# A change to a kernel

A Trainium2 kernel in Tile for eight cores. Each change is traced through the code before it is run; then its result is given, and at the end why.

## The inputs

From the reference program:

~~~python
D_MODEL = 4096
BATCH = 1
SEQ = 256
DEPTH = 1
GLA_HEADS = 8
GLA_DK = 128
GLA_DV = 256
GLA_QK_WIDTH = GLA_HEADS * GLA_DK
GLA_V_WIDTH = GLA_HEADS * GLA_DV
GLA_DECAY_RANK = 16
GLA_GATE_NORMALIZER = 16.0
GLA_LOG_DECAY_MIN = -1.0
GLA_CHUNK = 64
SWA_Q_HEADS = 32
SWA_KV_HEADS = 8
SWA_HEAD_DIM = 64
SWA_WINDOW = 128
SWA_Q_WIDTH = SWA_Q_HEADS * SWA_HEAD_DIM
SWA_KV_WIDTH = SWA_KV_HEADS * SWA_HEAD_DIM
IN_SPLITS = (GLA_QK_WIDTH, GLA_QK_WIDTH, GLA_V_WIDTH, GLA_V_WIDTH, GLA_DECAY_RANK,
             SWA_Q_WIDTH, SWA_KV_WIDTH, SWA_KV_WIDTH, SWA_Q_WIDTH, D_MODEL, D_MODEL)
IN_WIDTH = sum(IN_SPLITS)
RMS_EPS = 1e-6
kernel_name = "gla_swa_sink_gated_hybrid"
_drawn_inputs = setup_float32
def setup_float32(seed: int = 0) -> dict:
    key = jax.random.key(0)
    ks = jax.random.split(key, 13)
    f32 = jnp.float32
    x = jax.random.normal(ks[0], (BATCH, SEQ, D_MODEL), f32)
    norm_gains = 1.0 + 0.02 * jax.random.normal(ks[1], (DEPTH, D_MODEL), f32)
    w_in = jax.random.normal(ks[2], (DEPTH, D_MODEL, IN_WIDTH), f32) * D_MODEL ** -0.5
    b_gates = 0.1 * jax.random.normal(ks[3], (DEPTH, 2, D_MODEL), f32)
    w_decay_up = jax.random.normal(ks[4], (DEPTH, GLA_DECAY_RANK, GLA_QK_WIDTH), f32) * GLA_DECAY_RANK ** -0.5
    b_decay = 0.1 * jax.random.normal(ks[5], (DEPTH, GLA_QK_WIDTH), f32)
    gla_norm_gains = 1.0 + 0.02 * jax.random.normal(ks[6], (DEPTH, GLA_DV), f32)
    sinks = 0.5 * jax.random.normal(ks[7], (DEPTH, SWA_Q_HEADS), f32)
    w_gla_out = jax.random.normal(ks[8], (DEPTH, GLA_V_WIDTH, D_MODEL), f32) * GLA_V_WIDTH ** -0.5
    w_swa_out = jax.random.normal(ks[9], (DEPTH, SWA_Q_WIDTH, D_MODEL), f32) * SWA_Q_WIDTH ** -0.5
    w_out = jax.random.normal(ks[10], (DEPTH, D_MODEL, D_MODEL), f32) * D_MODEL ** -0.5
    final_norm_gain = 1.0 + 0.02 * jax.random.normal(ks[11], (D_MODEL,), f32)
    return {"x": x, "norm_gains": norm_gains, "w_in": w_in, "b_gates": b_gates,
            "w_decay_up": w_decay_up, "b_decay": b_decay, "gla_norm_gains": gla_norm_gains,
            "sinks": sinks, "w_gla_out": w_gla_out, "w_swa_out": w_swa_out,
            "w_out": w_out, "final_norm_gain": final_norm_gain}
def setup_float32(seed=0):
    import zlib
    import numpy as np
    out = dict(_drawn_inputs(seed))
    spreads = {}
    factors = {'norm_gains': 3.466,
     'b_gates': 4.638,
     'b_decay': 4.143,
     'gla_norm_gains': 23.487,
     'sinks': 49.417,
     'final_norm_gain': 8.249}
    for name, (base, spread) in spreads.items():
        noise = np.random.default_rng([zlib.crc32(name.encode()), seed]).standard_normal(out[name].shape)
        drawn = base * np.exp(spread * noise) if base else spread * noise
        out[name] = __import__('jax').numpy.asarray(drawn.astype(out[name].dtype))
    for name, factor in factors.items():
        out[name] = (out[name] * factor).astype(out[name].dtype)
    return out
def setup_inputs():
    return {k: jnp.asarray(v).astype(jnp.bfloat16) for k, v in setup_float32(0).items()}
~~~

## The kernel

This version passes the check below. Parts that the changes do not touch are left out, as marked.

~~~python
from contextlib import ExitStack
import concourse.bass as bass
from concourse import mybir
from concourse.libnrt import get_dma_mask_from_physical, logical_to_physical_core_id, ArmIdentity, PhysicalAddress
from concourse.masks import make_identity
BF = mybir.dt.bfloat16
F32 = mybir.dt.float32
ACT = mybir.ActivationFunctionType
ALU = mybir.AluOpType
AX = mybir.AxisListType
ALL = ("core_a", "core_b", "hbm")
D = 4096
KT = 32
EPS = 1e-6
O_GQ, O_GK, O_GV, O_GG, O_GD = 0, 1024, 2048, 4096, 6144
O_SQ, O_SK, O_SV, O_SG, O_GA, O_GB = 6160, 8208, 8720, 9232, 11280, 15376
NEG = -3.0e38
def input_shard_spec():
    return {
        "b_gates": (None, None, ALL),
        "w_decay_up": (None, None, ALL),
        "b_decay": (None, ALL),
        "sinks": (None, ALL),
        "w_gla_out": (None, None, ALL),
        "w_swa_out": (None, None, ALL),
        "w_out": (None, None, ALL),
        "final_norm_gain": (ALL,),
    }
def send_to_rank0(tc, cc, sem, buf, first):
    for arm in tc.SwitchCoreId([mybir.EngineType.Pool], n=128):
        rank = arm.logical % 8
        base = arm.logical - rank
        root = logical_to_physical_core_id(base, arm.node_id_4)
        if rank == 0:
            peers = [logical_to_physical_core_id(base + r, arm.node_id_4) for r in range(1, 8)]
            n = sum(bin(get_dma_mask_from_physical(p, root)).count("1") for p in peers)
            if first:
                cc.wait_entry_barrier(synchronizes=[buf[:, 1:8, :]])
            cc.wait_inc(sem, n, acquire=[buf[:, 1:8, :]])
        else:
            to = PhysicalAddress.from_phys(root, node_id=arm.node_id_4)
            cc.remote_dma(buf[:, rank, :], buf[:, 0, :], remote_sem=sem, pid=to.pnc, routing_id=to.rid,
                          dma_engine_mask=get_dma_mask_from_physical(arm.pa.phys, root))
def swap_pair(tc, cc, sem, mine, qk):
    nc = tc.nc
    for arm in tc.SwitchCoreId([mybir.EngineType.Pool], n=128):
        odd = arm.logical % 2
        peer = logical_to_physical_core_id(arm.logical ^ 1, arm.node_id_4)
        to = PhysicalAddress.from_phys(peer, node_id=arm.node_id_4)
        mask = get_dma_mask_from_physical(arm.pa.phys, peer)
        cc.remote_dma(qk[:, odd, :], mine[:, 1 - odd, :], remote_sem=sem, pid=to.pnc, routing_id=to.rid, dma_engine_mask=mask)
        nc.gpsimd.tensor_copy(qk[:, odd, :], mine[:, odd, :])
        cc.wait_inc(sem, bin(get_dma_mask_from_physical(peer, arm.pa.phys)).count("1"), acquire=[qk[:, 1 - odd, :]])
def kernel(tc, ins, outs):
    nc = tc.nc
    PE = mybir.EngineType.PE
    x = ins["x"][0]
    xr = x.rearrange("(b p) d -> p b d", p=128)
    w = ins["w_in"][0].rearrange("(k p) n -> p k n", p=128)
    wga = ins["w_gla_out"][0].rearrange("(k p) n -> p k n", p=128)
    wsw = ins["w_swa_out"][0].rearrange("(k p) n -> p k n", p=128)
    wo = ins["w_out"][0].rearrange("(k p) n -> p k n", p=128)
    out = outs[0][0]
    ds = bass.ds
    with tc.sbuf_pool(name="c", bufs=1) as cp, tc.sbuf_pool(name="u", bufs=10) as up, \
            tc.psum_pool(name="acc", bufs=6) as ap, tc.psum_pool(name="tp", bufs=2) as tp:
        def C(name, shape, dt=F32):
            return cp.tile(shape, dt, name=name)
        es1 = ExitStack()
        es2 = ExitStack()
        wp = es1.enter_context(tc.sbuf_pool(name="w", bufs=1))
        def W(name, shape, dt=F32, bufs=1):
            return wp.tile(shape, dt, name=name, bufs=bufs)
        def acc(shape, dt=F32, name="acc"):
            return ap.tile(shape, dt, tag="acc", name=name)
        def tps(shape, dt=F32, name="tp"):
            return tp.tile(shape, dt, tag="tp", name=name)
        sqz = W("sqz", [128, 4, 256], BF)
        nc.vector.memset(sqz[:], 0.0)
        idb = C("idb", [128, 128], BF)
        make_identity(nc, idb[:])
        nc.scalar.preload_act_table_set("natural_log_exp_and_others")
        XC = [(2 * i, 2) for i in range(4)] + [(4 * i, 4) for i in range(2, 8)]
        xn = [wp.tile([128, 2, 128 * n], BF, tag=f"xn{n}", name="xn", bufs=4) for _, n in XC]
        def load_x(eng, i):
            k0, n = XC[i]
            eng.dma_start(out=xn[i][:], in_=xr[:, :, k0 * 128:(k0 + n) * 128])
        vec = W("vec", [32, 128], BF)
        nc.scalar.dma_start(out=vec[:], in_=ins["norm_gains"][0].rearrange("(a b) -> a b", b=128))
        load_x(nc.scalar, 0)
        load_x(nc.scalar, 1)
        load_x(nc.scalar, 2)
        load_x(nc.scalar, 3)
        pid = nc.sync.partition_id()
        pair_off = (pid % 2) * O_GK + (pid // 2) * 256
        def ld(t, k0, n, c0, width, off, mul, m=8):
            if off is None:
                src = w[:, k0:k0 + n, ds(pair_off, width)]
            else:
                src = w[:, k0:k0 + n, ds(pid * mul + off, width)] if mul else w[:, k0:k0 + n, off:off + width]
            issue(nc.sync.dma_start(out=t[:, k0 % m:k0 % m + n, c0:c0 + width], in_=src))
        loads = []
        def issue(ins, depth=4):
            loads.append(ins)
            if len(loads) > 31 + depth:
                tc.add_manual_dep(ins.ins, loads[-1 - depth].ins.name,
                                  mybir.DependencyInfo(mybir.DependencyClass.Sync, mybir.DependencyReason.DATA), reason="load depth")
        def unit(width, name, m=8):
            return up.tile([128, m, width], BF, tag="u", name=name)
        w1, wg = [], []
        for c in range(4):
            w1.append(unit(512, "w1"))
            if c % 2 == 0:
                wg.append(unit(256, "wg", 16))
        for i, (k0, n) in enumerate(XC):
            if i >= 4:
                load_x(nc.sync, i)
            ld(w1[k0 // 8], k0, n, 256, 256, O_SQ, 256)
            ld(w1[k0 // 8], k0, n, 0, 256, O_GV, 256)
            ld(wg[k0 // 16], k0, n, 0, 256, O_GG, 256, 16)
        w2 = []
        for c in range(4):
            t = unit(400, "w2")
            ld(t, 8 * c, 8, 0, 256, None, 0)
            ld(t, 8 * c, 8, 256, 64, O_SK, 64)
            ld(t, 8 * c, 8, 320, 64, O_SV, 64)
            ld(t, 8 * c, 8, 384, 16, O_GD, 0)
            w2.append(t)
        vec2 = W("vec2", [11, 128], BF)
        nc.gpsimd.dma_start(out=vec2[0:8, :], in_=ins["b_gates"][0].rearrange("g (a b) -> (g a) b", b=128))
        nc.gpsimd.dma_start(out=vec2[8:9, :], in_=ins["b_decay"][0:1, :])
        nc.gpsimd.dma_start(out=vec2[9:11, :], in_=ins["gla_norm_gains"][0].rearrange("(a b) -> a b", b=128))
        sinkb = W("sinkb", [128, 4], BF)
        nc.gpsimd.dma_start(out=sinkb[:], in_=ins["sinks"][0].partition_broadcast(128))
        wdu = W("wdu", [16, 128], BF)
        nc.gpsimd.dma_start(out=wdu[:], in_=ins["w_decay_up"][0])
        idf = W("idf", [128, 128], F32)
        nc.gpsimd.tensor_copy(idf[:], idb[:])
        onesf = W("onesf", [128, 128], F32)
        nc.gpsimd.memset(onesf[:], 1.0)
        mhalf = C("mhalf", [128, 2])
        nc.gpsimd.memset(mhalf[:], -0.5)
        epst = W("epst", [128, 1])
        nc.gpsimd.memset(epst[:], EPS)
        svz = W("svz", [128, 2, 2, 128], BF)
        nc.gpsimd.memset(svz[:], 0.0)
        kz = W("kz", [128, 4, 128], BF)
        nc.gpsimd.memset(kz[:], 0.0)
        onesn = W("onesn", [128, 128], BF)
        nc.gpsimd.memset(onesn[:], 1.0 / 256.0)
        maskA = W("maskA", [128, 128], F32)
        nc.gpsimd.affine_select(out=maskA[:], in_=onesf[:], pattern=[[1, 128]], compare_op=ALU.is_ge,
                                fill=0.0, base=0, channel_multiplier=-1)
        nc.gpsimd.memset(maskA[0:64, 64:128], 0.0)
        maskS = W("maskS", [128, 256], F32)
        nc.gpsimd.memset(maskS[:], 0.0)
        nc.gpsimd.affine_select(out=maskS[:, 0:128], in_=maskS[:, 0:128], pattern=[[1, 128]],
                                compare_op=ALU.is_gt, fill=NEG, base=0, channel_multiplier=-1)
        nc.gpsimd.affine_select(out=maskS[:, 128:256], in_=maskS[:, 128:256], pattern=[[-1, 128]],
                                compare_op=ALU.is_ge, fill=NEG, base=0, channel_multiplier=1)
        gfb = C("gfb", [128, 512], BF)
        nc.gpsimd.dma_start(out=gfb[:], in_=ins["final_norm_gain"][:].partition_broadcast(128))
        hT = C("hT", [128, KT, 256], BF)
        gnT = W("gnT", [128, 32], F32)
        vecT = W("vecT", [128, 11], F32)
        og_all = C("og_all", [128, 8, 1024], BF)
        sig = C("sig", [128, 8, 256], BF)
        mg_all = [C(f"mg_all{h}", [128, 8, 512], BF) for h in range(2)]
        S = {"kz": kz}
        qk = W("qk", [128, 2, 256])
        with tc.manual_schedule(engines={PE, mybir.EngineType.Activation, mybir.EngineType.SP}):
            with tc.collective(replica_groups=[list(range(8))], shared_outs=[qk[:], og_all[:], mg_all[0][:], mg_all[1][:]], sems=4) as cc:
                wps = tps([128, 128])
                for _ in range(22):
                    nc.tensor.matmul(wps[:], lhsT=sqz[:, 0, 0:128], rhs=sqz[:, 1, 0:128], start=True, stop=True)
                vps = tps([128, 32], BF)
                nc.tensor.transpose(vps[:], vec[:], idb[0:32, 0:32])
                nc.vector.tensor_copy(gnT[:], vps[:])
                stat = W("stat", [128, 2, len(XC)])
                junk = W("junk", [128, 512], BF)
                P_sq = acc([128, 2, 256])
                P_v = acc([128, 2, 256])
                P_g = acc([128, 2, 256])
                TU = [(i, k0, n) for i, (k0, n) in enumerate(XC)]
                def transposes(u):
                    i, k0, n = TU[u]
                    t = tps([128, n, 256], BF)
                    o = (k0 - XC[i][0]) * 128
                    for j in range(n):
                        for b in range(2):
                            nc.tensor.transpose(t[:, j, b * 128:(b + 1) * 128], xn[i][:, b, o + j * 128:o + (j + 1) * 128], idb[:])
                    nc.vector.tensor_tensor(out=hT[:, k0:k0 + n, :], in0=t[:],
                                            in1=gnT[:, k0:k0 + n].unsqueeze(2).to_broadcast([128, n, 256]), op=ALU.mult)
                def proj1(u):
                    _, k0, n = TU[u]
                    for k in range(k0, k0 + n):
                        t = w1[k // 8]
                        st, en = k == 0, k == KT - 1
                        for i in range(2):
                            nc.tensor.matmul(P_sq[:, i, :], lhsT=t[:, k % 8, 256 + i * 128:384 + i * 128], rhs=hT[:, k, :],
                                             start=st and i == 0, stop=en, skip_group_check=True)
                        for b in range(2):
                            nc.tensor.matmul(P_v[:, b, :], lhsT=hT[:, k, b * 128:(b + 1) * 128], rhs=t[:, k % 8, 0:256],
                                             start=st and b == 0, stop=en, skip_group_check=True)
                        for i in range(2):
                            nc.tensor.matmul(P_g[:, i, :], lhsT=wg[k // 16][:, k % 16, i * 128:(i + 1) * 128], rhs=hT[:, k, :],
                                             start=st and i == 0, stop=en, skip_group_check=True)
                for i, (k0, n) in enumerate(XC):
                    for b in range(2):
                        nc.scalar.activation(out=junk[:, 0:128 * n], in_=xn[i][:, b, :], func=ACT.Square, scale=1.0 / 64.0,
                                             accum_out=stat[:, b, i:i + 1])
                transposes(0)
                for u in range(len(TU)):
                    if u + 1 < len(TU):
                        transposes(u + 1)
                    proj1(u)
                wS = []
                for c in range(2):
                    t = unit(256, "wS", 16)
                    for k0 in (16 * c, 16 * c + 8):
                        ld(t, k0, 8, 0, 256, O_SG, 256, 16)
                    wS.append(t)
                wB = []
                for grp in range(2):
                    for c in range(4):
                        t = unit(512, "wB")
                        for k0 in (8 * c, 8 * c + 4):
                            ld(t, k0, 4, 0, 512, O_GA if grp == 0 else O_GB, 512)
                        wB.append(t)
                xo = C("xo", [128, 2, 512], BF)
                nc.sync.dma_start(out=xo[:], in_=xr[:, :, ds(pid * 512, 512)])
                ms = W("ms", [128, 2])
                for i in range(1, len(XC)):
                    nc.gpsimd.tensor_tensor(out=stat[:, :, 0], in0=stat[:, :, 0], in1=stat[:, :, i], op=ALU.add)
                rs = W("rs", [128, 2])
                nc.gpsimd.tensor_scalar(out=ms[:], in0=stat[:, :, 0], scalar1=EPS, scalar2=None, op0=ALU.add)
                nc.gpsimd.tensor_tensor(out=rs[:], in0=ms[:], in1=mhalf[:], op=ALU.pow)
                rsw = W("rsw", [128, 2, 128])
                for b in range(2):
                    nc.gpsimd.tensor_scalar(out=rsw[:, b, :], in0=onesf[:], scalar1=rs[:, b:b + 1], scalar2=None, op0=ALU.mult)
                rsb = W("rsb", [128, 256])
                v = W("v", [128, 2, 256], BF)
                gz = W("gz", [128, 4, 256])
                P_qk = acc([128, 2, 256])
                P_n = acc([128, 2, 144])
                for k in range(KT):
                    st, en = k == 0, k == KT - 1
                    t = w2[k // 8]
                    for b in range(2):
                        nc.tensor.matmul(P_n[:, b, :], lhsT=hT[:, k, b * 128:(b + 1) * 128], rhs=t[:, k % 8, 256:400],
                                         start=st and b == 0, stop=en, skip_group_check=True)
                    for i in range(2):
                        nc.tensor.matmul(P_qk[:, i, :], lhsT=t[:, k % 8, i * 128:(i + 1) * 128], rhs=hT[:, k, :],
                                         start=st and i == 0, stop=en, skip_group_check=True)
                    if k == 15:
                        P_rs = tps([128, 256])
                        for b in range(2):
                            nc.tensor.matmul(P_rs[:, b * 128:(b + 1) * 128], lhsT=rsw[:, b, :], rhs=idf[:], start=True, stop=True)
                        nc.vector.tensor_copy(rsb[:], P_rs[:])
                        vp2 = tps([128, 11], BF)
                        nc.tensor.transpose(vp2[:], vec2[:], idb[0:11, 0:11])
                        nc.vector.tensor_copy(vecT[:], vp2[:])
                        for h in range(4):
                            o = (h % 2) * 64
                            nc.vector.scalar_tensor_tensor(out=sqz[o:o + 64, h, :], in0=P_sq[o:o + 64, h // 2, :], scalar=0.125,
                                                           in1=rsb[o:o + 64, :], op0=ALU.mult, op1=ALU.mult)
                        nc.vector.tensor_tensor(out=gz[:, 0:2, :], in0=P_g[:], in1=rsb[:].unsqueeze(1).to_broadcast([128, 2, 256]), op=ALU.mult)
                        for b in range(2):
                            nc.scalar.activation(out=v[:, b, :], in_=P_v[:, b, :], func=ACT.Copy, scale=rs[:, b:b + 1])
                gdn = W("gdn", [128, 2, 16], BF)
                skn = W("skn", [128, 2, 2, 64], BF)
                for b in range(2):
                    nc.vector.tensor_scalar(out=gdn[:, b, :], in0=P_n[:, b, 128:144], scalar1=rs[:, b:b + 1], scalar2=None, op0=ALU.mult)
                for b in range(2):
                    nc.scalar.activation(out=skn[:, b], in_=P_n[:, b, 0:64].unsqueeze(1).to_broadcast([128, 2, 64]),
# ... lines 276 to 283 left out
                gdT = W("gdT", [16, 256], BF)
                def st_small():
                    t = tps([128, 2, 256], BF)
                    for b in range(2):
                        nc.tensor.transpose(t[0:16, 1, b * 128:(b + 1) * 128], gdn[:, b, :], idb[:])
                    for b in range(2):
                        nc.tensor.transpose(t[:, 0, b * 128:(b + 1) * 128], skn[:, b].rearrange("p a c -> p (a c)"), idb[:])
                    nc.vector.tensor_copy(gdT[:], t[0:16, 1, :])
                    nc.vector.tensor_copy(skd[:], t[:, 0, :])
                def st_logit():
# ... lines 294 to 309 left out
                    E = [W(f"E{i}", [128, 4, 64]) for i in range(4)]
# ... lines 311 to 319 left out
                    S.update(qt=qt, kt=kt, qi=qi, ks=ks)
                def st_scores():
                    skd = S["skd"]
                    s0 = acc([128, 4, 128])
# ... lines 324 to 356 left out
                def st_gla1():
                    A = W("A", [128, 2, 128], BF)
# ... lines 359 to 369 left out
                    S.update(A=A, kz=kz)
                def st_gla2():
                    dec = S["dec"]
                    sf, sb = [], []
                    for n in range(3):
                        u = tps([128, 256]) if n % 2 else acc([128, 256])
                        nc.tensor.matmul(u[:], lhsT=S["kz"][:, n, :], rhs=v[:, n // 2, :], start=True, stop=True)
# ... lines 377 to 385 left out
                    S["st"] = sb
                def st_pT():
                    pT0 = W("pT0", [128, 4, 128], BF)
                    t = tps([128, 4, 128], BF)
# ... lines 390 to 398 left out
                    S.update(pT0=pT0, pT1=pT1)
                def st_pv():
                    ob = S["ob"] = W("ob", [128, 2, 256])
                    for t in range(2):
                        o = tps([128, 256])
                        for i in range(2):
                            nc.tensor.matmul(o[:, 0:128], lhsT=svz[:, 0, i, :], rhs=S["pT0"][:, 2 * t + i, :], start=i == 0, stop=i == 1)
                        for i in range(2):
                            for kb in range(2):
                                nc.tensor.matmul(o[:, 128:256], lhsT=svz[:, kb, i, :], rhs=S["pT1"][:, 2 * t + i, kb, :],
                                                 start=i == 0 and kb == 0, stop=i == 1 and kb == 1)
                        nc.vector.tensor_copy(ob[:, t, :], o[:])
                def st_gla3():
                    oa = S["oa"] = W("oa", [128, 2, 256])
                    o2 = S["o2"] = W("o2", [128, 2, 256], BF)
                    for vt in range(2):
# ... lines 415 to 420 left out
                                    nc.tensor.matmul(o[:, n * 64:(n + 1) * 64], lhsT=S["st"][n - 1][:, vs], rhs=S["qi"][:, n * 64:(n + 1) * 64],
                                                     start=False, stop=True, skip_group_check=True)
                        nc.vector.tensor_copy(oa[:, vt, :], o[:])
                        nc.gpsimd.tensor_tensor(out=o2[:, vt, :], in0=oa[:, vt, :], in1=oa[:, vt, :], op=ALU.mult)
                def st_gla4():
                    o = acc([128, 256])
                    for vt in range(2):
                        nc.tensor.matmul(o[:], lhsT=onesn[:], rhs=S["o2"][:, vt, :], start=vt == 0, stop=vt == 1)
                    r = W("ro", [128, 256])
                    nc.scalar.activation(out=r[:], in_=o[:], func=ACT.Ln, bias=epst[:])
                    nc.scalar.activation(out=r[:], in_=r[:], func=ACT.Exp, scale=-0.5)
                    for vt in range(2):
                        nc.vector.scalar_tensor_tensor(out=S["oa"][:, vt, :], in0=S["oa"][:, vt, :], scalar=vecT[:, 9 + vt:10 + vt],
                                                       in1=r[:], op0=ALU.mult, op1=ALU.mult)
                og = W("og", [128, 4, 256], BF)
                gs = W("gs", [128, 2, 256])
                def silu(i):
                    g, z = gs[:], gz[:, i:i + 2, :]
                    nc.gpsimd.tensor_scalar(out=g, in0=z, scalar1=-80.0, scalar2=None, op0=ALU.max)
                    nc.scalar.activation(out=g, in_=g, func=ACT.Exp, scale=-1.0)
                    nc.scalar.activation(out=g, in_=g, func=ACT.Ln, bias=1.0)
                    nc.scalar.activation(out=g, in_=g, func=ACT.Exp, scale=-1.0)
                    nc.gpsimd.tensor_tensor(out=z, in0=z, in1=g, op=ALU.mult)
                def st_silu_g():
                    silu(0)
                def st_silu_s():
                    silu(2)
                def st_og():
                    nc.vector.tensor_tensor(out=og[:, 2:4, :], in0=gz[:, 2:4, :], in1=S["ob"][:], op=ALU.mult)
                    nc.vector.tensor_tensor(out=og[:, 0:2, :], in0=gz[:, 0:2, :], in1=S["oa"][:], op=ALU.mult)
                    n = cc.remote_dma_broadcast_einops(og_all[:], og[:].rearrange("p a b -> p (a b)"), remote_sem=cc.sems[1],
                                                       repeat="R p f -> S p R f")
                    cc.wait_inc(cc.sems[1], n, acquire=[og_all[:]])
                steps = {(0, 1): [st_small], (0, 3): [st_logit, st_silu_g], (0, 5): [st_scores], (1, 0): [st_silu_s], (1, 1): [st_gla1],
                         (1, 2): [st_gla2], (1, 3): [st_gla3], (1, 4): [st_pT, st_gla4], (1, 5): [st_pv, st_og]}
                def z_out(P, grp):
                    for ct in range(4):
                        i = (grp - 1) * 4 + ct
                        z = W("z", [128, 256], F32, bufs=2)
                        nc.vector.tensor_tensor(out=z[:], in0=P[ct // 2][:, ct % 2, :], in1=rsb[:], op=ALU.mult)
                        nc.scalar.activation(out=sig[:, i, :], in_=z[:], func=ACT.Sigmoid, bias=vecT[:, i:i + 1])
                for grp in range(3):
                    nct = 2 if grp == 0 else 4
                    P = [acc([128, 2, 256]) for _ in range(nct // 2)]
                    for c8 in range(8):
                        for kk in range(4):
                            k = c8 * 4 + kk
                            t, kl = (wS[k // 16], k % 16) if grp == 0 else (wB[(grp - 1) * 4 + k // 8], k % 8)
                            for ct in range(nct):
                                nc.tensor.matmul(P[ct // 2][:, ct % 2, :], lhsT=t[:, kl, ct * 128:(ct + 1) * 128], rhs=hT[:, k, :],
                                                 start=k == 0 and ct % 2 == 0, stop=k == KT - 1, skip_group_check=True)
                        for s in steps.get((grp, c8), ()):
                            s()
                    if grp == 0:
                        nc.vector.tensor_tensor(out=gz[:, 2:4, :], in0=P[0][:], in1=rsb[:].unsqueeze(1).to_broadcast([128, 2, 256]), op=ALU.mult)
                    elif grp == 1:
                        z_out(P, grp)
                    else:
                        z_out(P, grp)
                wC = []
                for src, n in ((wga, 2), (wsw, 2), (wo, 4)):
                    for c in range(n):
                        t = unit(512, "wC")
                        for k0 in (0, 4):
                            issue(nc.sync.dma_start(out=t[:, k0:k0 + 4, :], in_=src[:, 8 * c + k0:8 * c + k0 + 4, :]))
                        wC.append(t)
                es1.close()
                sp = es2.enter_context(tc.sbuf_pool(name="s", bufs=2))
                mg = [sp.tile([128, 4, 128], BF, tag=f"mg{h}", name="mg", bufs=1) for h in range(2)]
                for h in range(2):
                    hs = slice(h * 128, (h + 1) * 128)
                    y2 = [[acc([128, 2, 128]) for _ in range(2)] for _ in range(2)]
                    ta = sp.tile([128, 4, 128], F32, tag="ta", name="ta")
                    tb = sp.tile([128, 4, 128], F32, tag="tb", name="tb")
                    for br, y in enumerate(y2):
                        for ct in range(4):
                            for kt in range(16):
                                o = (2 * br + kt % 2) * 256 + h * 128
                                nc.tensor.matmul(y[ct // 2][:, ct % 2, :], lhsT=wC[2 * br + kt // 8][:, kt % 8, ct * 128:(ct + 1) * 128],
                                                 rhs=og_all[:, kt // 2, o:o + 128], start=kt == 0, stop=kt == 15)
                            if ct % 2 == 1:
                                c2 = slice(ct - 1, ct + 1)
                                t = tb if br else ta
                                nc.vector.tensor_tensor(out=t[:, c2, :], in0=y[ct // 2][:], in1=sig[:, 4 * br + ct - 1:4 * br + ct + 1, hs], op=ALU.mult)
                                if br:
                                    nc.vector.tensor_tensor(out=mg[h][:, c2, :], in0=ta[:, c2, :], in1=tb[:, c2, :], op=ALU.add)
                    n = cc.remote_dma_broadcast_einops(mg_all[h][:], mg[h][:].rearrange("p a b -> p (a b)"), remote_sem=cc.sems[2 + h],
                                                       repeat="R p f -> S p R f")
                    cc.wait_inc(cc.sems[2 + h], n, acquire=[mg_all[h][:]])
            PIECES = [[(0, 512)], [(0, 256), (256, 192), (448, 64)]]
            rc = [sp.tile([128, 9, 256 + len(ps)], F32, name=f"rc{h}", bufs=1) for h, ps in enumerate(PIECES)]
            for t in rc:
                nc.gpsimd.memset(t[:, 1:8, :], 0.0)
                nc.gpsimd.memset(t[:, 8, 256:], 0.0)
                nc.gpsimd.memset(t[:, 8, 256:257], EPS)
            with tc.collective(replica_groups=[list(range(8))], shared_outs=[t[:, 0:8, :] for t in rc], sems=4) as cc:
                for h in range(2):
                    yj = sp.tile([128, 512], F32, tag="yj", name="yj")
                    for i, (c0, n) in enumerate(PIECES[h]):
                        o = acc([128, n])
                        cs = slice(c0, c0 + n)
                        nc.tensor.matmul(o[:], lhsT=idb[:], rhs=xo[:, h, cs], start=True, stop=False)
                        for kt in range(32):
                            nc.tensor.matmul(o[:], lhsT=mg_all[h][:, kt // 4, (kt % 4) * 128:(kt % 4 + 1) * 128],
                                             rhs=wC[4 + kt // 8][:, kt % 8, cs], start=False, stop=kt == 31)
                        k = 256 + i
                        nc.scalar.activation(out=yj[:, cs], in_=o[:], func=ACT.Square, scale=1.0 / 64.0, accum_out=rc[h][:, 0, k:k + 1])
                        nc.vector.tensor_tensor(out=rc[h][:, 0, :].bitcast(BF)[:, cs], in0=o[:], in1=gfb[:, cs], op=ALU.mult)
                        end = (c0 + n) // 2 if i + 1 < len(PIECES[h]) else 256 + len(PIECES[h])
                        send_to_rank0(tc, cc, cc.sems[h + i], rc[h][:, :, c0 // 2:end], h + i == 0)
                    ss = sp.tile([128, 1], F32, tag="ss", name="ss")
                    nc.vector.reduce_sum(out=ss[:], in_=rc[h][:, :, 256:], axis=AX.XY)
                    rf = sp.tile([128, 1], F32, tag="rf", name="rf")
                    nc.gpsimd.tensor_tensor(out=rf[:], in0=ss[:], in1=mhalf[:, 0:1], op=ALU.pow)
                    fo = sp.tile([128, 8, 512], BF, tag="fo", name="fo", bufs=1)
# ... lines 536 to 543 left out
~~~

## The check

Each version is built for the chip and then run in the instruction-level simulator with its race detector on. The run must end, and the outputs must be finite and agree with the reference within bounds. A version can fail by a data race, a semaphore race, a deadlock, NaN or inf, wrong values, a read of memory that it has not written, or a refusal by the build. The simulator fills memory that was never written with NaN and refuses most reads of bytes that still belong to an earlier tile. Tile gives a tile its slot at its first write; tiles of one tag take their slots in the order in which the code first writes them, while other ready work may be reordered; a deadlock over slots is found when the kernel is built.

## Change 1, to the kernel above

~~~diff
--- before.py
+++ after.py
@@ -51,6 +51,17 @@
         cc.remote_dma(qk[:, odd, :], mine[:, 1 - odd, :], remote_sem=sem, pid=to.pnc, routing_id=to.rid, dma_engine_mask=mask)
         nc.gpsimd.tensor_copy(qk[:, odd, :], mine[:, odd, :])
         cc.wait_inc(sem, bin(get_dma_mask_from_physical(peer, arm.pa.phys)).count("1"), acquire=[qk[:, 1 - odd, :]])
+def share_quarter(tc, cc, sem, hx, c):
+    for arm in tc.SwitchCoreId([mybir.EngineType.Pool], n=128):
+        q = arm.logical % 4
+        n = 0
+        for d in range(1, 4):
+            peer = logical_to_physical_core_id(arm.logical - q + (q - d) % 4, arm.node_id_4)
+            to = PhysicalAddress.from_phys(peer, node_id=arm.node_id_4)
+            cc.remote_dma(hx[:, 1 + d + 3 * c, :], hx[:, c, :], remote_sem=sem, pid=to.pnc, routing_id=to.rid,
+                          dma_engine_mask=get_dma_mask_from_physical(arm.pa.phys, peer))
+            n += bin(get_dma_mask_from_physical(peer, arm.pa.phys)).count("1")
+        cc.wait_inc(sem, n, acquire=[hx[:, 2 + 3 * c:5 + 3 * c, :]])
 def kernel(tc, ins, outs):
     nc = tc.nc
     PE = mybir.EngineType.PE
@@ -80,29 +91,28 @@
         idb = C("idb", [128, 128], BF)
         make_identity(nc, idb[:])
         nc.scalar.preload_act_table_set("natural_log_exp_and_others")
-        XC = [(2 * i, 2) for i in range(4)] + [(4 * i, 4) for i in range(2, 8)]
-        xn = [wp.tile([128, 2, 128 * n], BF, tag=f"xn{n}", name="xn", bufs=4) for _, n in XC]
-        def load_x(eng, i):
-            k0, n = XC[i]
-            eng.dma_start(out=xn[i][:], in_=xr[:, :, k0 * 128:(k0 + n) * 128])
-        vec = W("vec", [32, 128], BF)
-        nc.scalar.dma_start(out=vec[:], in_=ins["norm_gains"][0].rearrange("(a b) -> a b", b=128))
-        load_x(nc.scalar, 0)
-        load_x(nc.scalar, 1)
-        load_x(nc.scalar, 2)
-        load_x(nc.scalar, 3)
+        SLOTS = [(0, 0), (0, 1), (1, 0), (2, 0), (3, 0), (1, 1), (2, 1), (3, 1)]
+        XC = [(0, 2), (2, 2), (4, 4)]
+        pid_a = nc.scalar.partition_id()
+        vec = W("vec", [8, 128], BF)
+        xn = [W(f"xn{i}", [128, 2, 128 * n], BF) for i, (_, n) in enumerate(XC)]
+        for i, (k0, n) in enumerate(XC):
+            nc.scalar.dma_start(out=xn[i][:], in_=xr[:, :, ds((pid_a % 4) * 1024 + k0 * 128, n * 128)])
+            if i == 0:
+                nc.scalar.dma_start(out=vec[:], in_=ins["norm_gains"][0].rearrange("(a b) -> a b", b=128)[ds((pid_a % 4) * 8, 8), :])
         pid = nc.sync.partition_id()
         pair_off = (pid % 2) * O_GK + (pid // 2) * 256
-        def ld(t, k0, n, c0, width, off, mul, m=8):
+        def ld(t, i0, d, k0, n, c0, width, off, mul):
+            kd = ds(((pid + d) % 4) * 8 + k0, n)
             if off is None:
-                src = w[:, k0:k0 + n, ds(pair_off, width)]
+                src = w[:, kd, ds(pair_off, width)]
             else:
-                src = w[:, k0:k0 + n, ds(pid * mul + off, width)] if mul else w[:, k0:k0 + n, off:off + width]
-            issue(nc.sync.dma_start(out=t[:, k0 % m:k0 % m + n, c0:c0 + width], in_=src))
+                src = w[:, kd, ds(pid * mul + off, width)] if mul else w[:, kd, off:off + width]
+            issue(nc.sync.dma_start(out=t[:, i0:i0 + n, c0:c0 + width], in_=src))
         loads = []
         def issue(ins, depth=4):
             loads.append(ins)
-            if len(loads) > 31 + depth:
+            if len(loads) > 25 + depth:
                 tc.add_manual_dep(ins.ins, loads[-1 - depth].ins.name,
                                   mybir.DependencyInfo(mybir.DependencyClass.Sync, mybir.DependencyReason.DATA), reason="load depth")
         def unit(width, name, m=8):
@@ -112,56 +122,61 @@
             w1.append(unit(512, "w1"))
             if c % 2 == 0:
                 wg.append(unit(256, "wg", 16))
-        for i, (k0, n) in enumerate(XC):
-            if i >= 4:
-                load_x(nc.sync, i)
-            ld(w1[k0 // 8], k0, n, 256, 256, O_SQ, 256)
-            ld(w1[k0 // 8], k0, n, 0, 256, O_GV, 256)
-            ld(wg[k0 // 16], k0, n, 0, 256, O_GG, 256, 16)
+        for sl, (d, c) in enumerate(SLOTS):
+            for k0, n in ((0, 2), (2, 2)) if sl == 0 else ((0, 4),):
+                ld(w1[sl // 2], sl % 2 * 4 + k0, d, 4 * c + k0, n, 256, 256, O_SQ, 256)
+                ld(w1[sl // 2], sl % 2 * 4 + k0, d, 4 * c + k0, n, 0, 256, O_GV, 256)
+                ld(wg[sl // 4], sl % 4 * 4 + k0, d, 4 * c + k0, n, 0, 256, O_GG, 256)
         w2 = []
-        for c in range(4):
+        for d in range(4):
             t = unit(400, "w2")
-            ld(t, 8 * c, 8, 0, 256, None, 0)
-            ld(t, 8 * c, 8, 256, 64, O_SK, 64)
-            ld(t, 8 * c, 8, 320, 64, O_SV, 64)
-            ld(t, 8 * c, 8, 384, 16, O_GD, 0)
+            ld(t, 0, d, 0, 8, 0, 256, None, 0)
+            ld(t, 0, d, 0, 8, 256, 64, O_SK, 64)
+            ld(t, 0, d, 0, 8, 320, 64, O_SV, 64)
+            ld(t, 0, d, 0, 8, 384, 16, O_GD, 0)
             w2.append(t)
         vec2 = W("vec2", [11, 128], BF)
-        nc.gpsimd.dma_start(out=vec2[0:8, :], in_=ins["b_gates"][0].rearrange("g (a b) -> (g a) b", b=128))
-        nc.gpsimd.dma_start(out=vec2[8:9, :], in_=ins["b_decay"][0:1, :])
-        nc.gpsimd.dma_start(out=vec2[9:11, :], in_=ins["gla_norm_gains"][0].rearrange("(a b) -> a b", b=128))
         sinkb = W("sinkb", [128, 4], BF)
+        wdu = W("wdu", [16, 128], BF)
+        gfb = C("gfb", [128, 512], BF)
+        nc.sync.dma_start(out=vec2[0:8, :], in_=ins["b_gates"][0].rearrange("g (a b) -> (g a) b", b=128))
+        nc.sync.dma_start(out=vec2[8:9, :], in_=ins["b_decay"][0:1, :])
+        nc.sync.dma_start(out=vec2[9:11, :], in_=ins["gla_norm_gains"][0].rearrange("(a b) -> a b", b=128))
+        nc.sync.dma_start(out=wdu[:], in_=ins["w_decay_up"][0])
         nc.gpsimd.dma_start(out=sinkb[:], in_=ins["sinks"][0].partition_broadcast(128))
-        wdu = W("wdu", [16, 128], BF)
-        nc.gpsimd.dma_start(out=wdu[:], in_=ins["w_decay_up"][0])
         idf = W("idf", [128, 128], F32)
         nc.gpsimd.tensor_copy(idf[:], idb[:])
         onesf = W("onesf", [128, 128], F32)
-        nc.gpsimd.memset(onesf[:], 1.0)
+        nc.vector.memset(onesf[:], 1.0)
         mhalf = C("mhalf", [128, 2])
-        nc.gpsimd.memset(mhalf[:], -0.5)
+        nc.vector.memset(mhalf[:], -0.5)
         epst = W("epst", [128, 1])
-        nc.gpsimd.memset(epst[:], EPS)
+        nc.vector.memset(epst[:], EPS)
         svz = W("svz", [128, 2, 2, 128], BF)
-        nc.gpsimd.memset(svz[:], 0.0)
+        nc.vector.memset(svz[:], 0.0)
         kz = W("kz", [128, 4, 128], BF)
-        nc.gpsimd.memset(kz[:], 0.0)
+        nc.vector.memset(kz[:], 0.0)
         onesn = W("onesn", [128, 128], BF)
-        nc.gpsimd.memset(onesn[:], 1.0 / 256.0)
+        nc.vector.memset(onesn[:], 1.0 / 256.0)
         maskA = W("maskA", [128, 128], F32)
         nc.gpsimd.affine_select(out=maskA[:], in_=onesf[:], pattern=[[1, 128]], compare_op=ALU.is_ge,
                                 fill=0.0, base=0, channel_multiplier=-1)
         nc.gpsimd.memset(maskA[0:64, 64:128], 0.0)
         maskS = W("maskS", [128, 256], F32)
-        nc.gpsimd.memset(maskS[:], 0.0)
+        nc.vector.memset(maskS[:], 0.0)
         nc.gpsimd.affine_select(out=maskS[:, 0:128], in_=maskS[:, 0:128], pattern=[[1, 128]],
                                 compare_op=ALU.is_gt, fill=NEG, base=0, channel_multiplier=-1)
         nc.gpsimd.affine_select(out=maskS[:, 128:256], in_=maskS[:, 128:256], pattern=[[-1, 128]],
                                 compare_op=ALU.is_ge, fill=NEG, base=0, channel_multiplier=1)
-        gfb = C("gfb", [128, 512], BF)
         nc.gpsimd.dma_start(out=gfb[:], in_=ins["final_norm_gain"][:].partition_broadcast(128))
-        hT = C("hT", [128, KT, 256], BF)
-        gnT = W("gnT", [128, 32], F32)
+        hx = C("hx", [128, 8, 514])
+        hxb = hx[:].bitcast(BF)
+        def hT(sl, j, b=None):
+            return hxb[:, sl, j * 256:j * 256 + 256] if b is None else hxb[:, sl, j * 256 + b * 128:j * 256 + b * 128 + 128]
+        def hTk(k, b=None):
+            d, c = k // 8, k % 8 // 4
+            return hT(c if d == 0 else 1 + d + 3 * c, k % 4, b)
+        gnT = W("gnT", [128, 8], F32)
         vecT = W("vecT", [128, 11], F32)
         og_all = C("og_all", [128, 8, 1024], BF)
         sig = C("sig", [128, 8, 256], BF)
@@ -169,71 +184,75 @@
         S = {"kz": kz}
         qk = W("qk", [128, 2, 256])
         with tc.manual_schedule(engines={PE, mybir.EngineType.Activation, mybir.EngineType.SP}):
-            with tc.collective(replica_groups=[list(range(8))], shared_outs=[qk[:], og_all[:], mg_all[0][:], mg_all[1][:]], sems=4) as cc:
+            with tc.collective(replica_groups=[list(range(8))], shared_outs=[hx[:, 2:8, :], qk[:], og_all[:], mg_all[0][:], mg_all[1][:]], sems=6) as cc:
                 wps = tps([128, 128])
                 for _ in range(22):
                     nc.tensor.matmul(wps[:], lhsT=sqz[:, 0, 0:128], rhs=sqz[:, 1, 0:128], start=True, stop=True)
-                vps = tps([128, 32], BF)
-                nc.tensor.transpose(vps[:], vec[:], idb[0:32, 0:32])
+                vps = tps([128, 8], BF)
+                nc.tensor.transpose(vps[:], vec[:], idb[0:8, 0:8])
                 nc.vector.tensor_copy(gnT[:], vps[:])
                 stat = W("stat", [128, 2, len(XC)])
                 junk = W("junk", [128, 512], BF)
                 P_sq = acc([128, 2, 256])
                 P_v = acc([128, 2, 256])
                 P_g = acc([128, 2, 256])
-                TU = [(i, k0, n) for i, (k0, n) in enumerate(XC)]
                 def transposes(u):
-                    i, k0, n = TU[u]
+                    k0, n = XC[u]
                     t = tps([128, n, 256], BF)
-                    o = (k0 - XC[i][0]) * 128
                     for j in range(n):
                         for b in range(2):
-                            nc.tensor.transpose(t[:, j, b * 128:(b + 1) * 128], xn[i][:, b, o + j * 128:o + (j + 1) * 128], idb[:])
-                    nc.vector.tensor_tensor(out=hT[:, k0:k0 + n, :], in0=t[:],
+                            nc.tensor.transpose(t[:, j, b * 128:(b + 1) * 128], xn[u][:, b, j * 128:(j + 1) * 128], idb[:])
+                    nc.vector.tensor_tensor(out=hxb[:, k0 // 4, k0 % 4 * 256:(k0 % 4 + n) * 256].rearrange("p (k t) -> p k t", k=n), in0=t[:],
                                             in1=gnT[:, k0:k0 + n].unsqueeze(2).to_broadcast([128, n, 256]), op=ALU.mult)
-                def proj1(u):
-                    _, k0, n = TU[u]
-                    for k in range(k0, k0 + n):
-                        t = w1[k // 8]
-                        st, en = k == 0, k == KT - 1
+                def proj1(sl, j0, n):
+                    for j in range(j0, j0 + n):
+                        t, kl = w1[sl // 2], sl % 2 * 4 + j
+                        st, en = sl == 0 and j == 0, sl == 7 and j == 3
                         for i in range(2):
-                            nc.tensor.matmul(P_sq[:, i, :], lhsT=t[:, k % 8, 256 + i * 128:384 + i * 128], rhs=hT[:, k, :],
+                            nc.tensor.matmul(P_sq[:, i, :], lhsT=t[:, kl, 256 + i * 128:384 + i * 128], rhs=hT(sl, j),
                                              start=st and i == 0, stop=en, skip_group_check=True)
                         for b in range(2):
-                            nc.tensor.matmul(P_v[:, b, :], lhsT=hT[:, k, b * 128:(b + 1) * 128], rhs=t[:, k % 8, 0:256],
+                            nc.tensor.matmul(P_v[:, b, :], lhsT=hT(sl, j, b), rhs=t[:, kl, 0:256],
                                              start=st and b == 0, stop=en, skip_group_check=True)
                         for i in range(2):
-                            nc.tensor.matmul(P_g[:, i, :], lhsT=wg[k // 16][:, k % 16, i * 128:(i + 1) * 128], rhs=hT[:, k, :],
+                            nc.tensor.matmul(P_g[:, i, :], lhsT=wg[sl // 4][:, sl % 4 * 4 + j, i * 128:(i + 1) * 128], rhs=hT(sl, j),
                                              start=st and i == 0, stop=en, skip_group_check=True)
                 for i, (k0, n) in enumerate(XC):
                     for b in range(2):
                         nc.scalar.activation(out=junk[:, 0:128 * n], in_=xn[i][:, b, :], func=ACT.Square, scale=1.0 / 64.0,
                                              accum_out=stat[:, b, i:i + 1])
                 transposes(0)
-                for u in range(len(TU)):
-                    if u + 1 < len(TU):
-                        transposes(u + 1)
-                    proj1(u)
+                transposes(1)
+                share_quarter(tc, cc, cc.sems[4], hx, 0)
+                transposes(2)
+                nc.vector.tensor_tensor(out=stat[:, :, 0], in0=stat[:, :, 0], in1=stat[:, :, 1], op=ALU.add)
+                nc.vector.tensor_tensor(out=hx[:, 1, 512:514], in0=stat[:, :, 0], in1=stat[:, :, 2], op=ALU.add)
+                share_quarter(tc, cc, cc.sems[5], hx, 1)
+                proj1(0, 0, 2)
+                proj1(0, 2, 2)
+                for sl in range(1, 8):
+                    proj1(sl, 0, 4)
                 wS = []
                 for c in range(2):
                     t = unit(256, "wS", 16)
-                    for k0 in (16 * c, 16 * c + 8):
-                        ld(t, k0, 8, 0, 256, O_SG, 256, 16)
+                    for d in range(2):
+                        ld(t, 8 * d, 2 * c + d, 0, 8, 0, 256, O_SG, 256)
                     wS.append(t)
                 wB = []
                 for grp in range(2):
-                    for c in range(4):
+                    for d in range(4):
                         t = unit(512, "wB")
-                        for k0 in (8 * c, 8 * c + 4):
-                            ld(t, k0, 4, 0, 512, O_GA if grp == 0 else O_GB, 512)
+                        for k0 in (0, 4):
+                            ld(t, k0, d, k0, 4, 0, 512, O_GA if grp == 0 else O_GB, 512)
                         wB.append(t)
                 xo = C("xo", [128, 2, 512], BF)
                 nc.sync.dma_start(out=xo[:], in_=xr[:, :, ds(pid * 512, 512)])
                 ms = W("ms", [128, 2])
-                for i in range(1, len(XC)):
-                    nc.gpsimd.tensor_tensor(out=stat[:, :, 0], in0=stat[:, :, 0], in1=stat[:, :, i], op=ALU.add)
+                nc.gpsimd.tensor_tensor(out=ms[:], in0=hx[:, 1, 512:514], in1=hx[:, 5, 512:514], op=ALU.add)
+                for sl in (6, 7):
+                    nc.gpsimd.tensor_tensor(out=ms[:], in0=ms[:], in1=hx[:, sl, 512:514], op=ALU.add)
                 rs = W("rs", [128, 2])
-                nc.gpsimd.tensor_scalar(out=ms[:], in0=stat[:, :, 0], scalar1=EPS, scalar2=None, op0=ALU.add)
+                nc.gpsimd.tensor_scalar(out=ms[:], in0=ms[:], scalar1=EPS, scalar2=None, op0=ALU.add)
                 nc.gpsimd.tensor_tensor(out=rs[:], in0=ms[:], in1=mhalf[:], op=ALU.pow)
                 rsw = W("rsw", [128, 2, 128])
                 for b in range(2):
@@ -247,10 +266,10 @@
                     st, en = k == 0, k == KT - 1
                     t = w2[k // 8]
                     for b in range(2):
-                        nc.tensor.matmul(P_n[:, b, :], lhsT=hT[:, k, b * 128:(b + 1) * 128], rhs=t[:, k % 8, 256:400],
+                        nc.tensor.matmul(P_n[:, b, :], lhsT=hTk(k, b), rhs=t[:, k % 8, 256:400],
                                          start=st and b == 0, stop=en, skip_group_check=True)
                     for i in range(2):
-                        nc.tensor.matmul(P_qk[:, i, :], lhsT=t[:, k % 8, i * 128:(i + 1) * 128], rhs=hT[:, k, :],
+                        nc.tensor.matmul(P_qk[:, i, :], lhsT=t[:, k % 8, i * 128:(i + 1) * 128], rhs=hTk(k),
                                          start=st and i == 0, stop=en, skip_group_check=True)
                     if k == 15:
                         P_rs = tps([128, 256])
@@ -467,7 +486,7 @@
                             k = c8 * 4 + kk
                             t, kl = (wS[k // 16], k % 16) if grp == 0 else (wB[(grp - 1) * 4 + k // 8], k % 8)
                             for ct in range(nct):
-                                nc.tensor.matmul(P[ct // 2][:, ct % 2, :], lhsT=t[:, kl, ct * 128:(ct + 1) * 128], rhs=hT[:, k, :],
+                                nc.tensor.matmul(P[ct // 2][:, ct % 2, :], lhsT=t[:, kl, ct * 128:(ct + 1) * 128], rhs=hTk(k),
                                                  start=k == 0 and ct % 2 == 0, stop=k == KT - 1, skip_group_check=True)
                         for s in steps.get((grp, c8), ()):
                             s()
@@ -507,7 +526,7 @@
                     n = cc.remote_dma_broadcast_einops(mg_all[h][:], mg[h][:].rearrange("p a b -> p (a b)"), remote_sem=cc.sems[2 + h],
                                                        repeat="R p f -> S p R f")
                     cc.wait_inc(cc.sems[2 + h], n, acquire=[mg_all[h][:]])
-            PIECES = [[(0, 512)], [(0, 256), (256, 192), (448, 64)]]
+            PIECES = [[(0, 512)], [(0, 384), (384, 128)]]
             rc = [sp.tile([128, 9, 256 + len(ps)], F32, name=f"rc{h}", bufs=1) for h, ps in enumerate(PIECES)]
             for t in rc:
                 nc.gpsimd.memset(t[:, 1:8, :], 0.0)
~~~

### Trace

1. The diff, hunk by hunk.
 - `share_quarter`: three `remote_dma` and one `wait_inc` on Pool per call; touches `hx` and one semaphore.
 - Load prologue: `XC` shrinks to three chunks; `vec` becomes [8, 128]; `xn` becomes single tiles; `ld` takes rank-rotated k offsets; the depth constant goes from 31 to 25.
 - `w1` and `wg` loads follow `SLOTS`, `w2` loads go by `d`; the vec2 and wdu loads move to SP, most memsets to Vector; `gfb` is allocated earlier.
 - `hT` becomes `hx` [128, 8, 514] F32 with a bf16 view; `gnT` has 8 columns.
 - Collective: `hx[:, 2:8, :]` joins `shared_outs`; sems 4 to 6.
 - Transposes, `proj1`, statistics, `wS`, `wB`, P_n, P_qk and the group loop use the new indices.
 - `PIECES[1]` goes from three pieces to two.

2. Do the receive slots match the weights? Rank quarter q sends slot c to quarter (q-d)%4 at `hx[:, 1 + d + 3 * c, :]`. Thus a receiver p finds quarter (p+d)%4 in slot 1+d+3c. For c=0 the slots are 2, 3, 4; for c=1 they are 5, 6, 7. `SLOTS[2]`=(1,0), `SLOTS[4]`=(3,0), `SLOTS[5]`=(1,1), `SLOTS[7]`=(3,1): these agree. `ld` uses `((pid + d) % 4) * 8 + k0` with k0=4c, the same quarter and half. A peer is `arm.logical - q + (q - d) % 4`, so each group of four stays together.

3. Weight tile positions. For sl=0 the two trips write `w1[0]` rows 0:2 and 2:4, from k 0 and 2 of the own quarter. For sl=5, `w1[2]` rows 4:8 and `wg[1]` rows 4:8; `proj1(5,0,4)` reads kl=4..7 and `sl % 4 * 4 + j`=4..7. For sl=7, `w1[3]` 4:8 and `wg[1]` 12:16 are read likewise.
 In the later loop k=0 gives `hTk` slot 0, k=13 gives d=1, c=1, slot 5, j=1, and k=31 gives d=3, c=1, slot 7, j=3. `w2[d]` row k%8, `wS[k//16]` row 8*d+k%8, and `wB` at index k//8 all hold that row. The reordered contraction is the same sum.

4. Accumulation flags. `st` is true only at sl=0, j=0 and i or b 0, one start per bank for P_sq, P_v and P_g. The Trainium skill's PSUM page says `first_mm` clears the bits of the whole bank on the written quadrants; the second half's first matmul then finds clear bits and overwrites. The first start is on the first matmul of each tile, and sl=7, j=3 ends it. That holds.

5. Semaphores. Each rank waits for the sum of `get_dma_mask_from_physical(peer, arm.pa.phys)` over its three peers. The loop names them as destinations, while senders are (q+d); over d=1..3 both sets are the three other ranks, so n is the right total. Chunk 0 uses `cc.sems[4]`, chunk 1 `cc.sems[5]`, the broadcasts 1, 2 and 3. No increments mix. The index 5 fits `sems=6`.

6. Can the Pool waits form a cycle? Each arm issues all three sends before its wait, and a send's source depends only on that rank's transposes and statistics, never on a received slot. Every rank reaches its sends, so the waits are met. Only `send_to_rank0`'s non-sending root calls `wait_entry_barrier`; how a sending rank is held is behind `remote_dma`, and no printed line shows a fault. The receive slots have no local writer in any case.

7. Tag "u" has ten slots: four w1, two wg, four w2. First writes go w1[0], wg[0], w1[1], w1[2], wg[1], w1[3], then w2, the same order as their old first writes. `wS[0]` waits for w1[0], freed after `proj1(1,0,4)`, which needs no later load. The depth rule begins at load 30; 27 loads precede w2 and 16 are w2, and each dependence points back to load 25 or later, four loads earlier. No backward cycle appears. The vec2 and wdu loads sit on SP before the wS loads and are issued without waiting on compute.

8. Legality and layout. `hxb` has 1028 bf16 columns per slot; `hT(sl, 3)` ends at 1024, and fp32 columns 512:514 are bf16 columns 1024:1028. No overlap. `transposes(2)` uses [128, 4, 256] bf16, 2048 bytes, one bank. Its write to slot 1 covers columns 0:1024. `idb[0:8, 0:8]` suits the eight partitions of `vec`. The moved memsets target SBUF on Vector, and `maskS` is zeroed before its `affine_select` in code order.
 Space: xn falls from 12 KiB to 4 KiB, hx grows by 64 bytes; no shortage.

9. Statistics. Vector adds stat columns 0, 1, 2 and puts the result in `hx[:, 1, 512:514]`. `ms` adds slots 1, 5, 6 and 7 at 512:514. Slots 5..7 arrive with chunk 1, whose source is slot 1, so the value sums all four quarters.

10. Are all source bytes of each send written? Call c=0 reads `hx[:, c, :]`, that is slot 0, columns 0:514. Its writers are `transposes(0)`, bf16 0:512, and `transposes(1)`, bf16 512:1024, together fp32 0:512. The only local writer of columns 512:514 names slot 1: `nc.vector.tensor_tensor(out=hx[:, 1, 512:514], ...)`. Nothing memsets `hx`.
 Can a remote write fill them? Destinations are `1 + d + 3 * c` with d at least 1, hence slots 2..7, never slot 0.
 So eight bytes on each of 128 partitions in `hx[:, 0, 512:514]` are read by all three chunk 0 DMAs on every rank without any write. Call c=1 reads slot 1 in full and all of that is written.

11. Does that content matter? The copies land in slots 2, 3 and 4, columns 512:514. `ms` reads only 1, 5, 6 and 7, and matmuls stop at bf16 column 1024, so the values would not reach an output. The read itself remains: `hx` has a slot of its own in pool "c", which no earlier tile used, so its unwritten bytes hold the NaN fill, and the check lists a read of unwritten memory among the ways to fail. Whether the simulator applies that to a remote DMA source is not settled by any printed line; the Trainium skill does not say.

12. The tail. Pieces (0, 384) and (384, 128) send rc columns 0:192 and 192:258; the accumulators are columns 256 and 257, both written before the second send. `cc.sems[h + i]` gives 0, 1 and 2, all distinct. The 384-column fp32 output is 1536 bytes, within one bank. This closes clean.

13. Weighing. The slot mapping, weight order, semaphore totals, pool order and tail hold. One fault stands: the first exchange sends 514 columns of slot 0 when only 512 are written, on every rank and every schedule. It would be met at the first `share_quarter`, before any projection on received data. The expected failure is a read of memory never written; the remaining doubt is that the NaN bytes are dead, so a simulator that does not examine DMA sources would pass the kernel.

Verdict before the run: it reads memory that it has not written, or goes out of bounds (chance of passing: 33 in 100).

### Result

The version read memory that it had not written, or went out of bounds.

~~~text
concourse.bass_interp.WorkerFailure: Worker process crashed during simulation: 6 (exit code 1), 7 (exit code 1)
Worker 6 raised RuntimeError: Attempt to read data for sbuf tensor hx_217 (id: 35) accessed memory that's partially uninitialized
(The other workers' errors are in this exception's `raised`, and on stderr.)
~~~

## Trying a fix

Step 10 found it: the message's `hx_217` is tile `hx`, and "partially uninitialized" fits slot 0, whose fp32 columns 512:514 lack a writer when `share_quarter` sends all 514. A repair must initialize them before that send; zeroing the padding keeps the transfer whole.

~~~diff
--- before.py
+++ after.py
@@ -171,4 +171,5 @@
         nc.gpsimd.dma_start(out=gfb[:], in_=ins["final_norm_gain"][:].partition_broadcast(128))
         hx = C("hx", [128, 8, 514])
+        nc.vector.memset(hx[:, 0, 512:514], 0.0)
         hxb = hx[:].bitcast(BF)
         def hT(sl, j, b=None):
~~~

The memset supplies the only two unwritten columns of slot 0, and the chunk 0 sends depend on it, so every source byte is written. Slot 1 already gets its statistics. The copied zeros reach slots 2, 3 and 4, outside every reader. No tile, semaphore or count changes. The remaining risk is a second fault in the exchange, the load order or the tail that this early crash hid. Chance of passing: 87 in 100.

The patched version passed the check.

The run confirms that two uninitialized columns of slot 0 were the fault and that zeroing them is enough; it was not run on a chip. The patch gives every byte that the chunk 0 sends read a written value, but the printed code uses those bytes nowhere, so no output changes and the patch only quiets the check. It keeps the whole exchange, costs one Vector memset, and still sends eight unused bytes per partition. The try's "must initialize them" is too strict: ending the chunk 0 send in `share_quarter` at column 512 would also remove the read.

## Why change 1 failed

The check decides it: a version can fail by a read of memory that it has not written, and the runs show that a `remote_dma` source counts even where no later instruction uses the bytes. Before the change, `hT` had no side columns and no DMA sent it.

On a chip the stray bytes would land in slots 2, 3 and 4, whose last two columns the printed code never uses: only the checker objects (not run).

The trace in hindsight. Step 10 decided it. Step 7's counts hold: `SLOTS` has 8 entries, the first with two trips, so 9 trips of 3 loads give 27; `len(loads) > 29` first holds at load 30; and load 30 takes `loads[-5]`, load 26, so each dependence does point to load 25 or later. Step 6's "Only `send_to_rank0`'s non-sending root calls `wait_entry_barrier`" is correct for the printed lines. Steps 1 and 6 are wrong to treat `cc.wait_inc` as a wait on Pool: without `block_collective=True` it executes nothing and holds no engine itself, and this core's later accesses to the slots in `acquire=` wait for the count. Step 6's conclusion that no cycle forms is unaffected. The first result settles step 11's doubt: the simulator does refuse such a read. That the patched version passed supports the slot mapping and semaphore totals of steps 2 and 5.

To carry over. When a buffer gains trailing columns for a side value held in only one slot, check each whole-row send for the slots in which no instruction writes those columns, even if the receiver ignores them.
